# A change to a kernel

A Trainium2 kernel in raw Bass. Each change is traced through the code before it is run; then its result is given, and at the end why.

## The inputs

From the reference program:

~~~python
D_MODEL = 2048
BATCH = 1
SEQ = 256
DEPTH = 2
CHUNK = 64
N_MEM = 256
HEAD_DIM = 64
A_HEADS = 16
A_LEFT_CHUNKS = 8
A_BAND = (A_LEFT_CHUNKS + 1) * CHUNK
REL_CLIP = 128
B_HEADS = 16
B_KV_HEADS = 2
B_GROUP = B_HEADS // B_KV_HEADS
B_WINDOW = 128
B_LEFT_CHUNKS = B_WINDOW // CHUNK - 1
ROPE_THETA = 10000.0
A_W = A_HEADS * HEAD_DIM
B_QW = B_HEADS * HEAD_DIM
B_KW = B_KV_HEADS * HEAD_DIM
ATT_IN = 3 * A_W + B_QW + 2 * B_KW
ATT_OUT = A_W + B_QW
D_RNN = D_MODEL
RNN_BLOCKS = 16
RNN_BLOCK_W = D_RNN // RNN_BLOCKS
RNN_CONV = 4
LRU_C = 8.0
XA_HEADS = 4
XA_HEAD_DIM = 128
XA_W = XA_HEADS * XA_HEAD_DIM
D_FF = 5632
FFN_CONV = 3
EPS = 1e-6
N_ATT = (DEPTH + 1) // 2
N_REC = DEPTH // 2
kernel_name = "hybrid_chunked_relpos_swa_sink_rglru_convffn"
~~~

The reference program's inputs, by name, type and shape:

~~~text
x: float32 [1, 256, 2048]
mem: float32 [1, 256, 2048]
att_norm: float32 [1, 2048]
att_w_in: float32 [1, 2048, 4352]
att_a_qnorm: float32 [1, 64]
att_a_knorm: float32 [1, 64]
att_a_relbias: float32 [1, 16, 257]
att_b_qnorm: float32 [1, 64]
att_b_knorm: float32 [1, 64]
att_b_sinks: float32 [1, 16]
att_w_out: float32 [1, 2048, 2048]
rec_norm: float32 [1, 2048]
rec_w_in: float32 [1, 2048, 4096]
rec_conv_w: float32 [1, 4, 2048]
rec_conv_b: float32 [1, 2048]
rec_gate_a_w: float32 [1, 16, 128, 128]
rec_gate_a_b: float32 [1, 2048]
rec_gate_x_w: float32 [1, 16, 128, 128]
rec_gate_x_b: float32 [1, 2048]
rec_lambda: float32 [1, 2048]
rec_w_out: float32 [1, 2048, 2048]
mem_norm: float32 [2048]
xa_norm: float32 [2, 2048]
xa_wq: float32 [2, 2048, 512]
xa_wkv: float32 [2, 2048, 1024]
xa_qnorm: float32 [2, 128]
xa_knorm: float32 [2, 128]
xa_wo: float32 [2, 512, 2048]
ffn_norm: float32 [2, 2048]
ffn_w_up: float32 [2, 2048, 11264]
ffn_conv_w: float32 [2, 3, 11264]
ffn_conv_b: float32 [2, 11264]
ffn_w_down: float32 [2, 5632, 2048]
~~~

## The kernel

This version passes the check below. Parts that the changes do not touch are left out, as marked.

~~~python
import concourse.bass as bass
from concourse import mybir
from contextlib import ExitStack
import numpy as np
P = 128
D_MODEL, SEQ, N_MEM = 2048, 256, 256
KT = D_MODEL // P
TT = SEQ // P
CHUNK, HEAD_DIM = 64, 64
A_HEADS, B_HEADS, B_KV_HEADS, REL_CLIP = 16, 16, 2, 128
XA_HEADS, XA_DIM = 4, 128
XA_W = XA_HEADS * XA_DIM
A_W = A_HEADS * HEAD_DIM
D_FF = 5632
FT = D_FF // P
X_PARTS = (0, 1, 2, 4, 6, 8, 12, 16)
EPS = 1e-6
LRU_C = 8.0
SLOTS = 4
UE = 1024
COLS = 512
NEG = -1e30
SQ = 32
TOK_DOWN = FT // 2
X_TURNS = {8: (0, 0), 9: (0, 1), 10: (1, 0), 11: (1, 1)}
U_FULL = KT // 2
U_BLOCK = KT // 4
U_XA_OUT = XA_HEADS // 4
U_DOWN = FT // 4
N_BLOCKS = D_MODEL // (2 * P)
N_TOK = 8 * U_FULL + U_FULL // 2
N_MEMP = 4 * U_FULL
N_OUT = N_BLOCKS * U_BLOCK
N_XQ, N_XO = 2 * XA_HEADS, N_BLOCKS * U_XA_OUT
N_UP, N_DOWN = FT * U_BLOCK, N_BLOCKS * U_DOWN
N_REC = 16 * U_BLOCK
OUT1_ORDER = [(0, 0), (0, 1), (0, 2), (1, 0), (1, 1), (1, 2), (2, 0), (2, 1), (2, 2), (0, 3), (1, 3), (2, 3)]
WOVEN = [("x", 0), ("x", 1), ("x", 2), ("x", 3), ("x", 4), ("u", 0), ("x", 5), ("u", 1), ("x", 6), ("u", 2), ("x", 7), ("u", 3),
         ("u", 4), ("u", 5), ("u", 6), ("u", 7)]
U_UP = 2 * (KT // 2)
VALUE_AT, GATE_AT = 5, 13
HALO, RUN = 4, 4 + CHUNK
UP_ITER = FT // 4
MOVES = 16 * 16
FIRST_UNITS = [(b, u) for u in range(U_FULL - 2) for b in range(2)] + [(b, u) for b in range(2) for u in (U_FULL - 2, U_FULL - 1)]
FIRST_SQUARES = {1: (0,), 2: (1,), 3: (2, 3), 4: (4,), 5: (5, 6), 6: (7,)}
FIRST_ADDS = {5: ((0, 2, 2),), 7: ((4, 6, 2),), 8: ((0, 4, 2),), 9: ((0, 1, 1),)}
# ... lines 48 to 58 stand in the diff
        self.sem, self.n, self.i, self.per, self.at = sem, 0, None, 0, 0
    def mark(self, ins):
        ins.then_inc(self.sem, 1)
        self.n += 1
        return self.n
    def need(self, eng, n):
        eng.wait_ge(self.sem, n if self.i is None else n + self.i * self.per)
    def link(self, eng, ins):
        self.need(eng, self.mark(ins))
    def enter(self, i, per):
        self.i, self.per, self.at = i, per, self.n
    def leave(self, times):
        assert self.n - self.at == self.per, (self.n - self.at, self.per)
        self.i, self.n = None, self.at + self.per * times
def trunk(nc, t):
    F, R = mybir.dt.float32, mybir.dt.float32r
    ALU, ACT, X = mybir.AluOpType, mybir.ActivationFunctionType, mybir.AxisListType.X
    ctx = ExitStack()
    with ctx:
        top = [(nc.sbuf_base + 63) // 64 * 64]
        def at(name, offset, shape, dt=F):
            return nc.alloc_sbuf_tensor_at(name, [P] + shape, dt, offset=offset)
        def size(shape):
            n = 4
            for s in shape:
                n *= s
            return (n + 31) // 32 * 32
        def sb(name, shape, dt=F):
            o = top[0]
            top[0] += size(shape)
            return at(name, o, shape, dt)
        def sem(name):
            return ctx.enter_context(nc.semaphore(name))
        XT = top[0]
        xT = sb("xT", [KT, SEQ])
        XG = top[0]
        xg_hl = sb("xg_hl", [KT, 2, SEQ], R)
        xg_hi, xg_lo = xg_hl[:, :, 0, :], xg_hl[:, :, 1, :]
        raw = sb("raw", [SLOTS, UE])
        w_hi = sb("w_hi", [SLOTS, UE], R)
        w_lo = sb("w_lo", [SLOTS, UE], R)
        AR = top[0]
        a_hl = sb("a_hl", [FT, 2, SEQ], R)
        a_hi, a_lo = a_hl[:, :, 0, :], a_hl[:, :, 1, :]
        y_iter = at("y_iter", AR, [UP_ITER, 4, 2, SEQ])
        y_hl = y_iter[:, :, :, :, :].rearrange("p i k h n -> p (i k) h n")
        R1 = AR + size([KT, 2, SEQ])
        R2 = R1 + size([FT - KT, SEQ])
        FFN = top[0]
        UT, ZT = FFN, FFN + size([4, 4, RUN])
        u_t = sb("u_t", [4, 4, RUN])
        z_t = sb("z_t", [4, 4, RUN])
        y_up = at("y_up", UT, [TT, COLS])
        u_dn = at("u_dn", UT, [TT, 4, 4, SQ])
        z_dn = at("z_dn", ZT, [4, TT, 4, SQ])
        kmem = [at("kmem0", FFN, [XA_HEADS, N_MEM]), sb("kmem1", [XA_HEADS, N_MEM])]
        vmem = [at("vmem0", FFN + 4096, [TT, XA_W]), sb("vmem1", [TT, XA_W])]
        kmem_tok = [at("kmem_tok0", FFN, [TT, XA_W]), at("kmem_tok1", FFN + 2 * size([4, 4, RUN]), [TT, XA_W])]
        acc = sb("acc", [SEQ])
        rb = at("rb", top[0], [TT, P])
        u_sum = at("u_sum", top[0], [COLS])
        sq = sb("sq", [SEQ])
        r_bc = sb("r_bc", [SEQ])
        ident = sb("ident", [P])
        ones = sb("ones", [P])
        gains = sb("gains", [7, KT])
        fconv = sb("fconv", [FT * 2 * 4])
        rconst = sb("rconst", [KT, 8])
        c2 = sb("c2", [KT])
        c8 = sb("c8", [KT])
        hgain = sb("hgain", [6])
        neg_half = sb("neg_half", [16])
        r_tok = sb("r_tok", [8, TT])
        v_tok = sb("v_tok", [TT])
        assert top[0] <= nc.sbuf_usable_end, (top[0], nc.sbuf_usable_end)
        memT = at("memT", FFN, [KT, N_MEM])
        qT = at("qT", R1, [8, SEQ])
        kT = at("kT", R1 + 8192, [8, SEQ])
        bqT = at("bqT", R1 + 16384, [8, SEQ])
        bkT = at("bkT", R1 + 24576, [B_KV_HEADS, SEQ])
        bv = at("bv", R1 + 26624, [TT, P])
        small = R1 + 27648
        ss = at("ss", small, [16])
        rq = at("rq", small + 64, [2, 16])
        neg_max = at("neg_max", small + 192, [2, 8])
        sums = at("sums", small + 256, [2, 8])
        sink_e = at("sink_e", small + 320, [2, 8])
        sinks = at("sinks", small + 384, [4, 8])
        rsum = at("rsum", small + 512, [8])
        lam = at("lam", small + 576, [6, KT])
        v = at("v", R2, [TT, A_W])
        O0 = R2 + 8192
        o_hl = [at("o_hl0", O0, [8, 2, SEQ], R), at("o_hl1", R1, [8, 2, SEQ], R)]
        y_tok = at("y_tok", O0, [2, TT, COLS])
        y_sq = at("y_sq", O0 + 8192, [TT, COLS])
        y_rot = at("y_rot", O0 + 12288, [TT, COLS])
        x_sq_first = at("x_sq_first", O0, [KT // 2, 2 * SEQ])
        mask = at("mask", O0 + 16384, [SEQ + P])
        rope_t = at("rope_t", O0 + 16384 + 1536, [4, TT, HEAD_DIM])
        rope_g = y_rot[:, 0, 0:4 * HEAD_DIM].rearrange("p (a d) -> p a d", a=4)
        assert O0 + 16384 + 1536 + 2048 <= FFN
        probs = at("probs", XG, [2, 3 * COLS])
        probsT = at("probsT", XG + 12288, [3 * COLS])
        bv2 = at("bv2", XG + 24576, [TT, B_KV_HEADS, 2, HEAD_DIM])
        bias_at = [at("bias0", FFN + 2 * size([4, 4, RUN]), [3 * COLS]), at("bias1", XG + 12288 + 6144, [3 * COLS])]
        mem_sq = [at("mem_sq0", FFN + 4096, [TT, XA_W]), vmem[1]]
        xq = at("xq", R1, [XA_HEADS, SEQ])
        xq_sq = at("xq_sq", R1 + 4096, [XA_HEADS, SEQ])
        xp = at("xp", R1 + 8192, [XA_HEADS, TT, N_MEM])
        xpT = at("xpT", R1 + 16384, [XA_HEADS, 2, SEQ])
        xs = at("xs", R1 + 24576, [8, XA_HEADS, TT])
        x_sq = {name: at(f"x_sq_{name}", AR + 16384 if name == "out0" else R2 + 20480, [4, SEQ])
                for name in ("out0", "xo0", "out1", "xo1")}
        c_buf = at("c_buf", R1, [4, SEQ + 3])
        xr = at("xr", R1 + 4160, [4, SEQ])
        r_gate = at("r_gate", R1 + 8256, [4, SEQ])
        i_gate = at("i_gate", R1 + 12352, [4, SEQ])
        h_rec = at("h_rec", R1 + 16448, [4, SEQ])
        sqrt_t = at("sqrt_t", R1 + 20544, [4, SEQ])
        a_rec = at("a_rec", R2, [4, SEQ])
        u_rec = at("u_rec", R2 + 4096, [4, SEQ])
        g_rec = at("g_rec", R2 + 8192, [4, SEQ])
        gate_w = at("gate_w", R2 + 12288, [2, 4, P])
# ... lines 182 to 188 stand in the diff
        cross = at("cross", AR + size([FT - 1, 2, SEQ]), [2, SEQ])
        ps = ctx.enter_context(nc.psum_tensor("ps", [P, 8, COLS], F))
        raw_full = [sem(f"raw_full{s}") for s in range(SLOTS)]
        hi_done, lo_done, pe_unit = sem("hi_done"), sem("lo_done"), sem("pe_unit")
        gains_in, table_in, bias_in = sem("gains_in"), sem("table_in"), sem("bias_in")
        half_in, hi_half, ident_in = sem("half_in"), sem("hi_half"), sem("ident_in")
        mem_in = [sem(f"mem_in{j}") for j in range(4)]
        x_in = [sem(f"x_in{i}") for i in range(len(X_PARTS) - 1)]
        gate_w_in, fconv_in = sem("gate_w_in"), sem("fconv_in")
        ones_ready, rope_ready, bias_ok = sem("ones_ready"), sem("rope_ready"), sem("bias_ok")
        mem_hi, mem_lo, xg_h, xg_l = sem("mem_hi"), sem("mem_lo"), sem("xg_h"), sem("xg_l")
        first_sq, first_used = sem("first_sq"), sem("first_used")
        xsq_ready, xsq_used, acc_ready, ssq_ps = sem("xsq_ready"), sem("xsq_used"), sem("acc_ready"), sem("ssq_ps")
        var_ready, rtok_ready = sem("var_ready"), sem("rtok_ready")
        rb_ready, rbc_ps, rbc_ready = sem("rb_ready"), sem("rbc_ps"), sem("rbc_ready")
        tok_free, mem_free, ysq_ready, yvar_ready = sem("tok_free"), sem("mem_free"), sem("ysq_ready"), sem("yvar_ready")
        yrq_ready, yn_ready, yT_ps, yT_done = sem("yrq_ready"), sem("yn_ready"), sem("yT_ps"), sem("yT_done")
        s_even, s_ps, s_used, nmax_ready = sem("s_even"), sem("s_ps"), sem("s_used"), sem("nmax_ready")
        exp_done, prob_ready, bv2_ready = sem("exp_done"), sem("prob_ready"), sem("bv2_ready")
        pT_ps, pT_act, o_ps, o_done = sem("pT_ps"), sem("pT_act"), sem("o_ps"), sem("o_done")
        o_hi = sem("o_hi")
        proj_free = sem("proj_free")
        xq_ready, xs_ps, xvar_ready, xrq_ready, xqsq_ready = sem("xq_ready"), sem("xs_ps"), sem("xvar_ready"), sem("xrq_ready"), sem("xqsq_ready")
        xf_ready, xe_done, xp_ready, xpT_ps = sem("xf_ready"), sem("xe_done"), sem("xp_ready"), sem("xpT_ps")
        xpT_done, xo_ps, xo_hi, xo_lo = sem("xpT_done"), sem("xo_ps"), sem("xo_hi"), sem("xo_lo")
        up_out, zt_ready, ut_in, halo_done = sem("up_out"), sem("zt_ready"), sem("ut_in"), sem("halo_done")
        tap_done, mid_done, conv_done, gelu_done = sem("tap_done"), sem("mid_done"), sem("conv_done"), sem("gelu_done")
        g_ready, g_hi, g_lo = sem("g_ready"), sem("g_hi"), sem("g_lo")
        pad_ready, rtap_done, tap_ready, xr_ready = sem("pad_ready"), sem("rtap_done"), sem("tap_ready"), sem("xr_ready")
        cross_ready, u_scaled, c_scaled, g_scaled = sem("cross_ready"), sem("u_scaled"), sem("c_scaled"), sem("g_scaled")
        gates_ps, r_ready, i_ready, t_ready = sem("gates_ps"), sem("r_ready"), sem("i_ready"), sem("t_ready")
        a_ready, sqrt_ready, ix_ready, m_ready = sem("a_ready"), sem("sqrt_ready"), sem("ix_ready"), sem("m_ready")
        u_ready, h_ready, gp_ready = sem("u_ready"), sem("h_ready"), sem("gp_ready")
        ry_ready, ry_hi, ry_lo = sem("ry_ready"), sem("ry_hi"), sem("ry_lo")
        sp_exp, sp_done = sem("sp_exp"), sem("sp_done")
        xz_ready, x_tok_in, tile_ps, tile_done = sem("xz_ready"), sem("x_tok_in"), sem("tile_ps"), sem("tile_done")
        dn_out, dz_ready, du_in, dt_ps = sem("dn_out"), sem("dz_ready"), sem("du_in"), sem("dt_ps")
        out_done = sem("out_done")
        form_made, form_hi, form_lo = sem("form_made"), sem("form_hi"), sem("form_lo")
        t_loaded = [sem(f"t_loaded{s}") for s in range(2)]
        t_added = [sem(f"t_added{s}") for s in range(2)]
        wsum_ready, p1_out, sum_done = sem("wsum_ready"), sem("p1_out"), sem("sum_done")
        chains = {n: Chain(sem(f"{n}_self")) for n in ("act", "dve", "pool")}
        first = {}
        c = 0
        for name, n in (("tok", N_TOK), ("mem", N_MEMP), ("out0", N_OUT), ("xq0", N_XQ), ("xo0", N_XO), ("up0", N_UP), ("down0", N_DOWN),
                        ("rec", N_REC), ("out1", N_OUT), ("xq1", N_XQ), ("xo1", N_XO), ("up1", N_UP), ("down1", N_DOWN)):
            first[name] = c
            assert c % SLOTS == 0
            c += n
        N_UNITS = c
        LAST, SPLITS, RAW_OF = [], [], {}
        c, n = first["down1"], 0
        for q in range(2):
            for kind, u in LAST_ORDER[q]:
                LAST.append((q, kind, u, first["down1"] + len(SPLITS), n))
                if kind == "c":
                    SPLITS += [("w", c), ("w", c + 1)]
                else:
                    SPLITS += [("w", c), ("h", c + 1), ("t", n, 0), ("t", n, 1)]
                    RAW_OF[n] = c
                    n += 1
                c += 2
        assert c == N_UNITS
        END = first["down1"] + len(SPLITS)
        SPLIT_OF = {x[1]: first["down1"] + j for j, x in enumerate(SPLITS) if x[0] != "t"}
        WSUM_SPLIT = {(x[1], x[2]): first["down1"] + j for j, x in enumerate(SPLITS) if x[0] == "t"}
        SUM_BEFORE = {SPLIT_OF[c]: n for n, c in RAW_OF.items()}
        ADDS_AT = {e + b + SLOTS: (2 * q + b, e + b) for q, kind, u, e, _ in LAST if u == TOK_DOWN - 1 for b in range(2)}
        SUMS_FROM = [max(e for e, x in ADDS_AT.items() if x[0] == 1) + 1, WSUM_SPLIT[2 * PAIRED - 1, 1] + SLOTS]
        SUMS_AT = {SUMS_FROM[q] + j: (q, j) for q in range(2) for j in range(3)}
        fblock = {}
        n = 0
        for name, k in (("out0", N_BLOCKS), ("xo0", N_BLOCKS), ("down0", 4), ("rec", 16), ("out1", N_BLOCKS),
                        ("xo1", N_BLOCKS), ("down1", N_BLOCKS)):
            fblock[name] = n
            n += k
        cblock = {"rec": 0}
        ATT, MEM, XA0, FFN0, REC, XA1, FFN1 = range(7)
        GAIN = {MEM: 0, ATT: 1, REC: 2, XA0: 3, XA1: 4, FFN0: 5, FFN1: 6}
        XG_BEFORE = {ATT: 0, XA0: KT, FFN0: 2 * KT, REC: 3 * KT, XA1: 4 * KT, FFN1: 5 * KT}
        TOK = ["aq", "aq", "ak", "ak", "bkv", "bq", "bq", "av", "av"]
        TOK_FIRST = [U_FULL * b for b in range(5)] + [U_FULL * b + U_FULL // 2 for b in range(4, 8)]
        TOK_LAST = [f - 1 for f in TOK_FIRST[1:]] + [N_TOK - 1]
        TOK_LAST[0] = FIRST_UNITS.index((0, U_FULL - 1))
        TOK_UNITS = FIRST_UNITS + [(b, u) for b in range(2, len(TOK)) for u in range(TOK_LAST[b] - TOK_FIRST[b] + 1)]
        NEW_TILES = {FIRST_UNITS.index((0, u)): (2 * u, 2 * u + 1) for u in range(U_FULL)}
        NORMED = [b for b, kind in enumerate(TOK) if kind != "av"]
        EVAC = TOK_LAST
        TURN = [EVAC[b] + (4 if kind[0] == "a" else 6) + (b == 1) for b, kind in enumerate(TOK)]
        MEM_SPLIT = 3 * U_FULL
        STATS_AT = {ATT: U_FULL + 3, MEM: 5 * U_FULL}
        MEM_BLOCKS = ["k0", "v0", "k1", "v1"]
        BEFORE = [0, 1, 2, 3]
        BETWEEN = []
        for n in (4, 4, 4, 4, 4, 3, 3, 2):
            f = (BETWEEN[-1][2] or BETWEEN[-1][1])[-1] + 1 if BETWEEN else 4
            BETWEEN.append([[f], [f + 1], list(range(f + 2, f + n))])
        MEM_EVAC = {1: 0, 3: 1, 5: 2}
        KEYS_TURNED = {1: 0, 6: 1}
        assert BETWEEN[7][2] == [] and BETWEEN[7][1] == [31]
        def part_of(k):
            return sum(k >= e for e in X_PARTS[1:])
        def times(k, i, per):
            return k if i is None else k + i * per
        def split_hi(act, c, i=None, per=0):
            s = c % SLOTS
            act.wait_ge(raw_full[s], times(16 * (c // SLOTS + 1), i, 16 * (per // SLOTS)))
            if c >= SLOTS:
                act.wait_ge(pe_unit, times(c - SLOTS + 1, i, per))
            nc.scalar.activation(w_hi[:, s, :], raw[:, s, :], ACT.Copy).then_inc(hi_done, 1)
        def split_lo(dve, c, i=None, per=0):
            s = c % SLOTS
            dve.wait_ge(hi_done, times(c + 1, i, per))
            nc.vector.tensor_tensor(w_lo[:, s, :], raw[:, s, :], w_hi[:, s, :].bitcast(F),
                                    ALU.subtract).then_inc(lo_done, 1)
        def last_hi(act, e):
            s, x = e % SLOTS, SPLITS[e - first["down1"]]
            cols = slice(COLS if x[0] == "h" else 0, UE)
            if x[0] == "t" and x[2] == 0:
                act.wait_ge(t_added[x[1] % 2], 32 * (x[1] // 2 + 1))
# ... lines 310 to 316 stand in the diff
            act.wait_ge(pe_unit, e - SLOTS + 1)
            nc.scalar.activation(w_hi[:, s, cols], src, ACT.Copy).then_inc(hi_done, 1)
        def last_lo(dve, e):
# ... lines 320 to 326 stand in the diff
            nc.vector.tensor_tensor(w_lo[:, s, cols], src, w_hi[:, s, cols].bitcast(F), ALU.subtract).then_inc(lo_done, 1)
        def feature_unit(pe, c, k0, nk, hi, lo, bank, start, stop, middle=None):
            s = c % SLOTS
            pe.wait_ge(lo_done, c + 1)
            for k in range(nk):
                if middle and k == nk // 2:
                    middle()
                w = slice(k * P, (k + 1) * P)
                for q, (a, b) in enumerate(((w_hi, hi), (w_hi, lo), (w_lo, hi))):
                    last = nc.tensor.matmul(ps[:, bank, 0:SEQ], a[:, s, w], b[:, k0 + k, :],
                                            start=start and k == 0 and q == 0, stop=stop and k == nk - 1 and q == 2)
            last.then_inc(pe_unit, 1)
        def pair_part(pe, c, k0, ks, x, bank, start, stop, i=None, per=0, ready=None, done=True):
            s = c % SLOTS
            pe.wait_ge(lo_done, times(c + 1, i, per))
            for k in ks:
                xk = k0 + k - ks[0]
                if ready:
                    ready(xk)
                both = x[:, xk, :, :].rearrange("p a n -> p (a n)")
                for m in range(2):
                    w = slice((2 * k + m) * P, (2 * k + m + 1) * P)
                    nc.tensor.matmul(ps[:, bank + m, :], w_hi[:, s, w], both, start=start and k == ks[0],
                                     stop=False, skip_group_check=True)
                for m in range(2):
                    w = slice((2 * k + m) * P, (2 * k + m + 1) * P)
                    last = nc.tensor.matmul(ps[:, bank + m, SEQ:2 * SEQ], w_lo[:, s, w], x[:, xk, 0, :], start=False,
                                            stop=stop and k == ks[-1], skip_group_check=True)
            if done:
                last.then_inc(pe_unit, 1)
        def pair_unit(pe, c, k0, x, bank, start, stop, i=None, per=0, ready=None):
            pair_part(pe, c, k0, range(4), x, bank, start, stop, i, per, ready)
        def sum_part(pe, c, ks, x, bank, ready, done=True):
            s = c % SLOTS
            pe.wait_ge(lo_done, c + 1)
            for k in ks:
                ready(k)
                for m in range(2):
                    w = slice((2 * k + m) * P, (2 * k + m + 1) * P)
                    for q, (a, b) in enumerate(((w_hi, 0), (w_hi, 1), (w_lo, 0))):
                        last = nc.tensor.matmul(ps[:, bank + m, 0:SEQ], a[:, s, w], x[:, k, b, :],
                                                start=k == 0 and q == 0, stop=k == XA_HEADS - 1 and q == 2)
            if done:
                last.then_inc(pe_unit, 1)
        def token_unit(pe, c, k0, nk, hi, lo, bank, start, stop, ready=None, bank_free=None, i=None, per=0):
            s, n = c % SLOTS, UE // nk
            if c == 0:
                pe.wait_ge(hi_half, 1)
            else:
                pe.wait_ge(hi_done, times(c + 1, i, per))
            for k in range(nk):
                if ready:
                    ready(k0 + k)
                if c == 0 and k == 1:
                    pe.wait_ge(hi_done, 1)
                for tt in range(TT):
                    if bank_free and k == 0:
                        bank_free(tt)
                    for q, a in enumerate((hi, lo)):
                        nc.tensor.matmul(ps[:, bank + tt, 0:n], a[:, k0 + k, tt * P:tt * P + P], w_hi[:, s, k * n:k * n + n],
                                         start=start and k == 0 and q == 0, stop=False)
            pe.wait_ge(lo_done, times(c + 1, i, per))
            for k in range(nk):
                for tt in range(TT):
                    last = nc.tensor.matmul(ps[:, bank + tt, 0:n], hi[:, k0 + k, tt * P:tt * P + P], w_lo[:, s, k * n:k * n + n],
                                            start=False, stop=stop and k == nk - 1)
            last.then_inc(pe_unit, 1)
        def by_chunk(x):
            return x.rearrange("p (q t) -> p q t", t=TT)
        def by_tile_order(x):
            return x.rearrange("p (t q) -> p q t", t=TT)
        def stat_cols(n):
            return ps[:, 3 if n in (FFN0, FFN1) else 7, COLS - TT:COLS]
        def stats_pe(pe, n):
            pe.wait_ge(acc_ready, n + 1)
            for tt in range(TT):
                last = nc.tensor.matmul(stat_cols(n)[:, tt:tt + 1], acc[:, tt * P:(tt + 1) * P], ones[:, 0:1],
# ... lines 404 to 431 left out
        def sum_squares(pool, src, tiles):
            ch = chains["pool"]
            for tile in tiles:
                x = src[:, tile, :]
# ... lines 436 to 444 left out
        def _(sp):
# ... lines 446 to 454 left out
            half = UE // 2
            sp.dma_start(raw[:, 0, 0:half], t["w_stream"][0, :, 0:half]).then_inc(half_in, 16)
            x_part(0)
            sp.dma_start(raw[:, 0, half:UE], t["w_stream"][0, :, half:UE]).then_inc(raw_full[0], 16)
# ... lines 459 to 465 left out
            for c in range(SLOTS, 4 * SLOTS):
                sp.wait_ge(lo_done, c - SLOTS + 1)
# ... lines 468 to 474 left out
            def units(c0, c1):
                with sp.Fori(c0 // SLOTS, c1 // SLOTS) as i:
                    for s in range(SLOTS):
                        sp.wait_ge(lo_done, i * SLOTS + (s + 1 - SLOTS))
# ... lines 479 to 490 left out
            def sums_first(n):
                c, z = RAW_OF[n], n % 2
                if n >= 2:
                    sp.wait_ge(lo_done, WSUM_SPLIT[n - 2, 0] + 1)
                    sp.wait_ge(wsum_ready, 2 * (n - 2) + 1)
                sp.dma_start(t_in[:, z, 0:COLS], t["w_stream"][c, :, 0:COLS]).then_inc(t_loaded[z], 16)
                sp.dma_start(t_in[:, z, COLS:UE], t["w_stream"][c + 1, :, COLS:UE]).then_inc(t_loaded[z], 16)
            for n in range(2):
                sums_first(n)
            for c in range(first["down1"], N_UNITS):
                old = c - SLOTS
                sp.wait_ge(lo_done, SPLIT_OF.get(old, old) + 1)
# ... lines 503 to 507 left out
                if c - 1 in RAW_OF.values():
                    sp.dma_start(raw[:, c % SLOTS, COLS:UE], t["w_stream"][c, :, COLS:UE]).then_inc(raw_full[c % SLOTS], 16)
# ... lines 510 to 557 left out
        def _(pe):
            def transposes(nb):
# ... lines 560 to 568 left out
                for ft in range(B_KV_HEADS if kv else 4):
                    for tt in range(TT):
                        src = y_sq[:, tt, ft * P:(ft + 1) * P] if kv else y_tok[:, nb % 2, tt, ft * P:(ft + 1) * P]
                        last = nc.tensor.transpose(ps[:, aux + ft // 2, (ft % 2) * SEQ + tt * P:(ft % 2) * SEQ + (tt + 1) * P],
                                                   src, ident[:, :])
# ... lines 574 to 622 left out
            def turn(g):
# ... lines 624 to 628 left out
                for o in range(4):
                    for e, src in enumerate((8 + o, 2 * o, 2 * o + 1)):
                        n = 3 * o + e
                        last = nc.tensor.transpose(ps[:, 3 + n // 4, (n % 4) * P:(n % 4 + 1) * P], pb[:, src * P:(src + 1) * P],
# ... lines 633 to 786 left out
            def last_section():
# ... lines 788 to 799 left out
                def paired(u, e, n):
                    j = n % PAIRED
                    first_cols, second_cols = slice(0, COLS), slice(COLS, UE)
# ... lines 803 to 807 left out
                    if j % 2 == 0:
                        pe.wait_ge(form_lo, min(n // 2, PAIRED // 2 - 1) + 1)
# ... lines 810 to 818 left out
                    for x, products in enumerate(work):
# ... lines 820 to 822 left out
                        pe.wait_ge(lo_done, e + x + 1)
                        for cols, form, bank in products:
                            last = product(e + x, cols, form, bank, False, j == PAIRED - 1 and bank >= 4, True)
                        last.then_inc(pe_unit, 1)
                pe.wait_ge(proj_free, fblock["down1"] + 2)
                for q, kind, u, e, n in LAST:
# ... lines 829 to 831 left out
                    begin, end = u == PAIRED, u == TOK_DOWN - 1
# ... lines 833 to 839 left out
                pe.wait_ge(lo_done, c + 1)
# ... lines 841 to 911 left out
        def _(act):
# ... lines 913 to 931 left out
            A(w_hi[:, 0, 0:UE // 2], raw[:, 0, 0:UE // 2], ACT.Copy).then_inc(hi_half, 1)
            x_tile(1)
            act.wait_ge(raw_full[0], 16)
            A(w_hi[:, 0, UE // 2:UE], raw[:, 0, UE // 2:UE], ACT.Copy).then_inc(hi_done, 1)
# ... lines 936 to 939 left out
            for c in range(N_TOK):
# ... lines 941 to 944 left out
                if c in EVAC:
# ... lines 946 to 952 left out
                    for tt in range(TT):
                        src, cols = ps[:, 2 * (b % 2) + tt, :], COLS
                        if TOK[b] == "bkv":
                            ch.link(act, A(bv[:, tt, :], src[:, P:2 * P], ACT.Copy, scale=r_tok[:, ATT, tt:tt + 1]))
                            cols = P
                        dst = y_tok[:, nb % 2, tt, 0:cols] if b in NORMED else v[:, tt, (b - 7) * COLS:(b - 6) * COLS]
                        last = A(dst, src[:, 0:cols], ACT.Copy, scale=r_tok[:, ATT, tt:tt + 1])
# ... lines 960 to 971 left out
                for nb, b in enumerate(NORMED):
                    if c == TURN[b] + 1:
                        act.wait_ge(yT_ps, nb + 1)
                        aux = 4 + 2 * (nb % 2)
                        for e in range(1 if TOK[b] == "bkv" else 2):
                            src = ps[:, aux + e, :]
# ... lines 978 to 984 left out
                            last = A(flat(dst), src, ACT.Copy, scale=gain)
# ... lines 986 to 1050 left out
            def out_section(name):
                units, c0, n = UNITS[name], first[name], AFTER[name]
                def body(i, c0, b0):
                    for pos in range(4 * units):
# ... lines 1055 to 1059 left out
                        if q is not None:
                            act.wait_ge(xsq_used, times(SQ_BEFORE[name] + b0 + q, i, 4))
                            act.wait_ge(proj_free, times(fblock[name] + b0 + q + 3, i, 4))
                            for m in range(2):
                                k = 2 * (b0 + q) + m
                                dst = xg_hi[:, k, :] if i is None else flat(xg_hi[:, bass.ds(i * 8 + k, 1), :])
                                src = xT[:, k, :] if i is None else flat(xT[:, bass.ds(i * 8 + k, 1), :])
                                A(dst, src, ACT.Copy, scale=column(gains_flat, GAIN[n] * KT + k, i, 8)).then_inc(xg_h, 1)
# ... lines 1068 to 1279 left out
            for e in range(first["down1"] + SLOTS, END):
# ... lines 1281 to 1290 left out
                if pos - 1 in FORMS_AT:
                    b = FORMS_AT.index(pos - 1)
# ... lines 1293 to 1296 left out
        def _(dve):
            ch = chains["dve"]
            V = nc.vector
            def low(dst, src, gain, hi, count):
                V.scalar_tensor_tensor(dst, src, gain, hi.bitcast(F), ALU.mult, ALU.subtract).then_inc(count, 1)
# ... lines 1302 to 1307 left out
            def x_add(at, x, n):
                src = x_sq_first[:, x:x + n, :]
                dve.wait_ge(first_sq, x + n)
                V.tensor_tensor(x_sq_first[:, at:at + n, :], x_sq_first[:, at:at + n, :], src, ALU.add).then_inc(first_used, 1)
# ... lines 1312 to 1483 left out
            def out_section(name):
                units, c0, n = UNITS[name], first[name], AFTER[name]
                def body(i, c0, b0):
                    if i is not None:
                        ch.enter(i, 4)
                    for pos in range(4 * units):
# ... lines 1490 to 1500 left out
                        if q is not None:
                            dve.wait_ge(proj_free, times(fblock[name] + b0 + q + 3, i, 4))
                            for m in range(2):
                                k = 2 * (b0 + q) + m
                                dve.wait_ge(xg_h, times(XG_BEFORE[n] + k + 1, i, 8))
                                if i is None:
                                    dst, src, hi = xg_lo[:, k, :], xT[:, k, :], xg_hi[:, k, :]
                                else:
                                    dst, src, hi = (flat(z[:, bass.ds(i * 8 + k, 1), :]) for z in (xg_lo, xT, xg_hi))
                                low(dst, src, column(gains_flat, GAIN[n] * KT + k, i, 8), hi, xg_l)
# ... lines 1511 to 1596 left out
                                y_up[:, tt, :].rearrange("p (c j) -> p c j", j=SQ)).then_inc(zt_ready, 1)
            def conv(l, i, back, half, tiles):
                b = 2 * (l * UP_ITER - back) + half
                if tiles[0] == 0:
                    dve.wait_ge(halo_done, times(b + 1, i, 2))
                for j, count in ((1, mid_done), (0, conv_done)):
                    for m in tiles:
                        dve.wait_ge(tap_done if j else mid_done, times(4 * b + m + 1, i, 8))
                        y = chunks(y_tile(half, m - 4 * back, i))
                        V.scalar_tensor_tensor(y, u_t[:, :, m, HALO - 2 + j:RUN - 2 + j], column(fconv, 4 * (4 * (1 - half) + m) - 32 * back + j, i, 32),
                                               y, ALU.mult, ALU.add).then_inc(count, 1)
            def product(l, i, back):
                b = l * UP_ITER - back
                dve.wait_ge(conv_done, times(8 * b + 8, i, 8))
                dve.wait_ge(gelu_done, times(b + 1, i, 1))
                gate, value = (pair_tiles(y_hl[:, :, half, :], -4 * back, 4, i, 4) for half in range(2))
                V.tensor_tensor(value, value, gate, ALU.mult).then_inc(g_ready, 1)
            def value_lo(l, i, back):
                dve.wait_ge(g_hi, times(l * UP_ITER - back + 1, i, 1))
                V.tensor_tensor(pair_tiles(a_lo, -4 * back, 4, i, 4), pair_tiles(y_hl[:, :, 1, :], -4 * back, 4, i, 4),
                                pair_tiles(a_hi, -4 * back, 4, i, 4).bitcast(F), ALU.subtract).then_inc(g_lo, 1)
            def value_slot(l, i, u):
                if isinstance(i, int) and i == UP_ITER:
                    if u == VALUE_AT:
                        conv(l, i, 1, 1, range(4))
                    if u == VALUE_AT + 1:
                        product(l, i, 1)
                    if u == VALUE_AT + 2:
                        value_lo(l, i, 1)
                    return
                if u in (VALUE_AT, VALUE_AT + 1):
                    x = 2 * (u - VALUE_AT)
                    conv(l, i, 1, 1, (x, x + 1))
                if u == VALUE_AT + 2:
                    product(l, i, 1)
                if u == VALUE_AT + 4:
                    value_lo(l, i, 1)
            def up_section(l):
                c0 = first[f"up{l}"]
                def body(i, turns={}):
                    for u in range(8 if i is None else 0, U_UP):
                        split_lo(dve, c0 + u + SLOTS, i, U_UP)
                        if u in turns:
                            x_turn(*turns[u])
                        if u % 8 == 7:
                            up_turn(l, i, u // 8)
                        if u < 10 and i is not None:
                            value_slot(l, i, u)
                        if u in (GATE_AT, GATE_AT + 1):
                            x = 2 * (u - GATE_AT)
                            conv(l, i, 0, 0, (x, x + 1))
                if l:
                    dve.wait_ge(xsq_used, SQ_BEFORE["xo1"] + N_BLOCKS + 1)
                body(None, X_TURNS if l else {})
                body(1)
                if l:
                    dve.wait_ge(x_tok_in, MOVES)
                with dve.Fori(2, UP_ITER) as i:
                    body(i)
            def x_turn(tt, half):
                ks = slice(half * KT // 2, (half + 1) * KT // 2)
                V.transpose(x_turned[:, :, tt, ks, :].rearrange("p a k j -> p k a j"),
                            xT[:, ks, tt * P:(tt + 1) * P].rearrange("p k (a i) -> p k a i", a=4)).then_inc(xz_ready, 1)
            def tile_adds(n):
                for tt in range(TT):
                    x = x_tok[:, n, tt, :]
                    V.tensor_tensor(x, x, ps[:, 2 * (n % 2) + tt, :], ALU.add).then_inc(tile_done, 1)
            def forms(b):
                ch.link(dve, V.tensor_tensor(a_f[:, 4 * b:4 * b + 4, :, 0, :],
                                              a_hi[:, 4 * b:4 * b + 4, :].rearrange("p k (t n) -> p k t n", t=TT).bitcast(F),
                                              a_lo[:, 4 * b:4 * b + 4, :].rearrange("p k (t n) -> p k t n", t=TT).bitcast(F), ALU.add))
                a11, a21, a12, a22 = (s_f[:, 2 * b:2 * b + 2, f, 0, :] for f in range(4))
                s1, s2, s3, s4 = (s_f[:, 2 * b:2 * b + 2, f, 1, :] for f in range(4))
                ch.link(dve, V.tensor_tensor(s1, a21, a22, ALU.subtract))
                ch.link(dve, V.tensor_tensor(s2, s1, a11, ALU.subtract))
                V.tensor_tensor(s3, a11, a21, ALU.subtract)
                V.tensor_tensor(s4, a12, s2, ALU.add).then_inc(form_made, 1)
# ... lines 1674 to 1683 stand in the diff
            def product_sums(q, part):
                n0, n1 = 2 * q, 2 * q + 1
                if part == 0:
                    dve.wait_ge(p1_out, q + 1)
                    ch.link(dve, V.tensor_tensor(x_tok[:, n0, 0, :], x_tok[:, n0, 0, :], u_sum[:, :], ALU.add))
                    ch.link(dve, V.tensor_tensor(u_sum[:, :], u_sum[:, :], ps[:, 6, :], ALU.add))
                    ch.link(dve, V.tensor_tensor(x_tok[:, n1, 0, :], x_tok[:, n1, 0, :], u_sum[:, :], ALU.subtract))
                if part == 1:
                    ch.link(dve, V.tensor_tensor(u_sum[:, :], u_sum[:, :], ps[:, 7, :], ALU.add))
                    V.tensor_tensor(x_tok[:, n0, 1, :], x_tok[:, n0, 1, :], u_sum[:, :], ALU.add)
                    ch.link(dve, V.tensor_tensor(x_tok[:, n1, 1, :], x_tok[:, n1, 1, :], u_sum[:, :], ALU.subtract))
                if part == 2:
                    x = x_tok[:, n1, :, :]
                    ins = V.tensor_tensor(x, x, ps[:, 5, :].unsqueeze(1).to_broadcast([P, TT, COLS]), ALU.add)
                    ins.then_inc(sum_done, 1)
                    dve.wait_ge(sum_done, q + 1)
            def last_section():
                c0 = first["down1"]
                for e in range(c0 + SLOTS, END + SLOTS):
                    pos = e - SLOTS - c0
                    if e in SUMS_AT:
                        q, part = SUMS_AT[e]
                        dve.wait_ge(pe_unit, WSUM_SPLIT[PAIRED * (q + 1) - 1, 1] + 1)
                        product_sums(q, part)
                    if e in ADDS_AT and ADDS_AT[e][0] < 3:
                        n, done = ADDS_AT[e]
                        dve.wait_ge(pe_unit, done + 1)
                        tile_adds(n)
                    if e in SUM_BEFORE:
                        weight_sums(SUM_BEFORE[e])
                    if e < END:
                        last_lo(dve, e)
                    if pos < 9:
                        value_slot(1, UP_ITER, pos)
                    if pos in FORMS_AT:
                        forms(FORMS_AT.index(pos))
                    if pos - 1 in FORMS_AT:
                        b = FORMS_AT.index(pos - 1)
                        dve.wait_ge(form_hi, b + 1)
                        V.tensor_tensor(s_hl[:, 2 * b:2 * b + 2, :, 1, :].rearrange("p a f n -> p (a f) n"),
                                        s_f[:, 2 * b:2 * b + 2, :, 1, :].rearrange("p a f n -> p (a f) n"),
                                        s_hl[:, 2 * b:2 * b + 2, :, 0, :].rearrange("p a f n -> p (a f) n").bitcast(F), ALU.subtract).then_inc(form_lo, 1)
                for tt in range(TT):
                    dve.wait_ge(tile_ps, tt + 1)
                    x = x_tok[:, 3, tt, :]
                    V.tensor_tensor(x, x, ps[:, 2 + tt, :], ALU.add).then_inc(tile_done, 1)
            def rec_block(i, q):
                dve.wait_ge(cross_ready, times(cblock["rec"] + q + 1, i, 4))
                if q in (2, 3) and i is not None:
                    dve.wait_ge(ry_ready, i)
                part = 2 * (q % 2)
                dst = g_rec[:, part:part + 2, :] if q in (2, 3) else c_buf[:, part:part + 2, 3:3 + SEQ]
                V.tensor_tensor(dst, cross[:, :, :], ps[:, part:part + 2, 0:SEQ], ALU.add).then_inc(proj_free, 1)
                if q in (1, 3):
                    dve.wait_ge(proj_free, times(fblock["rec"] + q + 3, i, 4))
                    dst = g_rec[:, :, :] if q == 3 else c_buf[:, :, 3:3 + SEQ]
                    V.tensor_tensor(dst, dst, r_bc[:, :].unsqueeze(1).to_broadcast([P, 4, SEQ]),
                                    ALU.mult).then_inc(g_scaled if q == 3 else c_scaled, 1)
            def rec_taps(i, j):
                for m in range(4):
                    if j == 2:
                        dve.wait_ge(rtap_done, times(m + 1, i, 4))
                    else:
                        dve.wait_ge(tap_ready, times(4 * (1 - j) + m + 1, i, 8))
                    V.scalar_tensor_tensor(xr[:, m, :], c_buf[:, m, j:j + SEQ], column(rconst_flat, 8 * m + j, i, 32),
                                           xr[:, m, :], ALU.mult, ALU.add).then_inc(tap_ready if j else xr_ready, 1)
            def rec_scan(i, u):
                a, s, x = flat(a_rec[:, :, :]), flat(sqrt_t[:, :, :]), flat(u_rec[:, :, :])
                if u == 9:
                    dve.wait_ge(a_ready, times(4, i, 4))
                    dve.wait_ge(sqrt_ready, times(1, i, 1))
                    if i is not None:
                        dve.wait_ge(ry_lo, i)
                    V.scalar_tensor_tensor(x, a, 1.0, s, ALU.add, ALU.mult).then_inc(m_ready, 1)
                    dve.wait_ge(ix_ready, times(1, i, 1))
                    dve.wait_ge(m_ready, times(1, i, 1))
                    V.tensor_tensor(x, x, flat(i_gate[:, :, :]), ALU.mult).then_inc(u_ready, 1)
# ... lines 1761 to 1854 left out
        def _(pool):
# ... lines 1856 to 1957 left out
            def last_section():
                for n, c in RAW_OF.items():
                    z = n % 2
                    pool.wait_ge(t_loaded[z], 32 * (n // 2 + 1))
                    for h in range(2):
                        pool.dma_start(t_in[:, z, h * COLS:(h + 1) * COLS], t["w_stream"][c + 1, :, 0:COLS],
                                       accum_op=ALU.add).then_inc(t_added[z], 16)
            def gate_load(i):
                src = t["gate_w"][:, 0, :, :, :] if i is None else t["gate_w"][:, bass.ds(i, 1), :, :, :].rearrange("p q w m n -> p (q w) m n")
                pool.dma_start(gate_w[:, :, :, :], src).then_inc(gate_w_in, 16)
# ... lines 1968 to 1989 left out
def _stream(inp):
# ... lines 1991 to 2009 left out
    for l in range(2):
# ... lines 2011 to 2022 left out
        if l:
            down = down[[TOK_DOWN * (2 * q + b) + u for q in range(2) for _, u in LAST_ORDER[q] for b in range(2)]]
# ... lines 2025 to 2081 left out
~~~

## The check

Each version is built for the chip and then run in the instruction-level simulator with its race detector on. The run must end, and the outputs must be finite and agree with the reference within bounds. A version can fail by a data race, a semaphore race, a deadlock, NaN or inf, wrong values, a read of memory that it has not written, or a refusal by the build. The simulator fills memory that was never written with NaN and refuses most reads of bytes that still belong to an earlier tile.

## Change 1, to the kernel above

~~~diff
--- before.py
+++ after.py
@@ -48,11 +48,11 @@
 MEM_SUMS = {1: (0,), 2: (1, 2), 3: (3,)}
 XO_BANK = (0, 4, 2, 6, 0, 2, 0, 2)
 UP_BANK = (4, 6)
-PAIRED = 6
-LAST_ORDER = [[("c", u) for u in range(6, 11)] + [x for j in range(4) for x in (("s", j), ("c", 11 + 2 * j), ("c", 12 + 2 * j))]
-              + [("s", 4), ("c", 19), ("s", 5), ("c", 20), ("c", 21)],
-              [("c", u) for u in range(6, 9)] + [x for j in range(6) for x in (("s", j), ("c", 9 + 2 * j), ("c", 10 + 2 * j))] + [("c", 21)]]
-FORMS_AT = [0, 2, 10]
+PAIRED = 8
+LAST_ORDER = [[("c", u) for u in range(8, 13)] + [x for j in range(7) for x in (("s", j), ("c", 13 + j))]
+              + [("s", 7), ("c", 20), ("c", 21)],
+              [("c", u) for u in range(8, 11)] + [x for j in range(8) for x in (("s", j), ("c", 11 + j))] + [("c", u) for u in range(19, 22)]]
+FORMS_AT = [0, 2, 11, 22]
 XQ_ORDER = [(0, 0), (1, 0), (0, 1), (2, 0), (1, 1), (3, 0), (2, 1), (3, 1)]
 class Chain:
     def __init__(self, sem):
@@ -182,7 +182,7 @@
         x_turned = at("x_turned", AR + size([FT - 9, 2, SEQ]), [4, TT, KT, SQ])
         x_tok = at("x_tok", XT, [4, TT, COLS])
         t_in = at("t_in", FFN + 2 * size([4, 4, RUN]), [2, UE])
-        t_raw = at("t_raw", XG + size([PAIRED, 4, 2, P]), [2, UE])
+        t_raw = at("t_raw", ZT, [UE])
         s_f = at("s_f", XG, [PAIRED, 4, 2, P])
         s_hl = at("s_hl", XG, [PAIRED, 4, 2, P], R)
         a_f = s_f[:, :, :, :, :].rearrange("p a (k t) h n -> p (a k) t h n", t=TT)
@@ -310,7 +310,7 @@
                 src = t_in[:, x[1] % 2, :]
             elif x[0] == "t":
                 act.wait_ge(wsum_ready, 2 * x[1] + 2)
-                src = t_raw[:, x[1] % 2, :]
+                src = t_raw[:, :]
             else:
                 act.wait_ge(raw_full[x[1] % SLOTS], 16 * (x[1] // SLOTS + 1))
                 src = raw[:, x[1] % SLOTS, cols]
@@ -320,7 +320,7 @@
             s, x = e % SLOTS, SPLITS[e - first["down1"]]
             cols = slice(COLS if x[0] == "h" else 0, UE)
             if x[0] == "t":
-                src = (t_raw if x[2] else t_in)[:, x[1] % 2, :]
+                src = t_raw[:, :] if x[2] else t_in[:, x[1] % 2, :]
             else:
                 src = raw[:, x[1] % SLOTS, cols]
             dve.wait_ge(hi_done, e + 1)
@@ -1674,10 +1674,12 @@
             def weight_sums(n):
                 c, z = RAW_OF[n], n % 2
                 b21, b22 = (raw[:, x % SLOTS, COLS:UE] for x in (c, c + 1))
-                t1, t2, t4 = t_in[:, z, 0:COLS], t_raw[:, z, 0:COLS], t_raw[:, z, COLS:UE]
+                t1, t2, t4 = t_in[:, z, 0:COLS], t_raw[:, 0:COLS], t_raw[:, COLS:UE]
                 for x in (c, c + 1):
                     dve.wait_ge(raw_full[x % SLOTS], 16 * (x // SLOTS + 1))
                 dve.wait_ge(t_added[z], 32 * (n // 2 + 1))
+                if n:
+                    dve.wait_ge(lo_done, WSUM_SPLIT[n - 1, 1] + 1)
                 V.tensor_tensor(t2, t1, b22, ALU.add).then_inc(wsum_ready, 1)
                 dve.wait_ge(wsum_ready, 2 * n + 1)
                 V.tensor_tensor(t4, t2, b21, ALU.add).then_inc(wsum_ready, 1)
~~~

### Trace

1. Hunks in order.
 - Constants: `PAIRED` goes from 6 to 8, `LAST_ORDER` is rewritten, and `FORMS_AT` becomes [0, 2, 11, 22]. These drive `SPLITS`, `RAW_OF`, `WSUM_SPLIT`, `SUMS_AT` and `ADDS_AT`.
 - `t_raw` moves from the tail of XG, two slots, to ZT, one slot of `[UE]`. `s_f` and `s_hl` grow with `PAIRED`.
 - `last_hi` and `last_lo` read `t_raw[:, :]`.
 - `weight_sums` writes the single slot, and waits `lo_done >= WSUM_SPLIT[n - 1, 1] + 1` for n > 0.

2. Does each quarter cover every u once? For q=0: c 8..12, then s0 c13 up to s6 c19, then s7 c20 c21. That is 14 c and 8 s, or 22 = `TOK_DOWN`. For q=1: c 8..10, s0 c11 up to s7 c18, c 19..21, again 22. The c count advances 2·22·2 = 88 = `N_DOWN`, so `assert c == N_UNITS` holds. `_stream` reorders by the same list, so stream and consumer agree.

3. Group bounds: `begin, end = u == PAIRED, u == TOK_DOWN - 1`. In both quarters c8 is first and c21 last, so the first and last writers of the c banks stay at the ends. The paired banks use `j == PAIRED - 1 and bank >= 4` with j = n % 8, so the last is s7. The start flags are in omitted lines.

4. Space. XG holds `xg_hl`, 16·2·256·4 = 32768 bytes. `s_f` is 8·4·2·128·4 = 32768, an exact fit; the old `t_raw` at XG+24576 would have overlapped it, but it has left. The new `t_raw` takes 4096 bytes of ZT's 4352. `t_in` starts at FFN + 2·4352, just behind ZT, so the two do not meet.

5. `forms(b)` fills `a_f[:, 4b:4b+4]` and `s_f[:, 2b:2b+2]`. Four entries give b = 0..3, tiles 0..15, which are exactly u 0..7. Could forms(3) overwrite XG that the up section still reads? Before any forms, `last_lo` at pos 0 waits `hi_done` for e = c0+4, whose `last_hi` waited `pe_unit >= c0+1`. By then all up1 units are complete, so the readers of `xg` are finished.

6. Do the forms arrive before the matmuls? In q=0 relative splits: five c take 0..9; s_j starts at 10+6j: s0 10, s2 22, s4 34, s6 46, s7 52; c20 is 56, c21 is 58, 59. PE waits `form_lo >= min(n // 2, 3) + 1`: s0 wants 1, s2 wants 2, s4 wants 3, s6 wants 4. The low parts are issued at pos 1, 3, 12, 23. Pos 23 splits e = c0+27, which needs `pe_unit` through relative unit 23 only. Unit 46 is later, so no cycle forms. For q=1, n//2 is 4..7 and the minimum holds it at 4, already met.

7. Single-slot `t_raw`: could weight_sums(n) overwrite data still being split? The readers are `last_hi` and `last_lo` of ("t", n-1, 1). The low split waits `hi_done`, then increments `lo_done` on completion. The new wait covers that exact index. Trip n=1: `WSUM_SPLIT[0, 1]` = c0+13, so it waits for c0+14. weight_sums(1) runs at e = c0+16, after `last_lo(c0+13)` was issued on the same queue, so the wait can be met.
 Middle trip n=8: q=1 starts at 60 and s0 at 66, while `WSUM_SPLIT[7, 1]` is 55. Last, n=15: s7 at 108, previous second sum split at 105. Always earlier.

8. Within the slot, `t4` reads `t2` after `wsum_ready >= 2n + 1`, and the scalar split waits `2n + 2`. Both halves are therefore written under the new name before the scalar split reads them. All operands are fp32 SBUF, legal for VectorE. The Trainium skill says same-engine program order does not make a read-after-write safe on VectorE; here each reuse has a semaphore.

9. Who used ZT last? `z_t` belongs to the up turns, `z_dn` to the down turns that the printed counts place in down0. weight_sums(0) runs at e = c0+10, pos 6. At pos 5 `value_slot` runs `conv(1, 11, 1, 1, ...)`: b = 2·(11−1)+1 = 21, and `halo_done` is awaited at 21+1+22 = 44, the last of 2·22 halves. It also waits `tap_done` for all four tiles, and those taps read `u_t`. So the vector queue has passed the completion of the last `u_t` before it writes ZT. The step from `ut_in` (the move out of `z_t`) to `halo_done` is in omitted lines; the names and the data dependence support it.

10. Raw ring with denser s units: RAW_OF is now spaced by 4 raw units. Loading c waits for the low split of c−4, which can itself be a RAW_OF unit. The old order already had that spacing once (s4, c19, s5). Lines 503 to 507 decide the extra waits. `sums_first(n)` waits for the first t split of n−2 and for its `wsum_ready`; both depend on earlier loads. Where sums_first is called for n >= 2 is left out. RAW_OF[n+2] is now 8 units after RAW_OF[n] instead of at least 10, and weight_sums(n+2) precedes the low split that loading RAW_OF[n+2]+4 awaits. A call within 11 units of RAW_OF[n] still works.

11. Final sums. q=0: `ADDS_AT` is 62 and 63, `SUMS_FROM[0]` 64, so sums at 64..66. q=1's s0 is at 66, and the sums precede `last_lo(66)` on the queue, so PE cannot use the low part of split 66 before those sums are issued. Printed lines do not show the wait on `sum_done`, but the ordering point is the same kind as before. q=1: s7's t1 is 111, `SUMS_FROM[1]` 115, sums at 115..117, while `END` is 120. The c adds come at 122, after the sums as in the old order. The wait `WSUM_SPLIT[PAIRED * (q + 1) - 1, 1]` indexes n = 7 and 15, both present.

12. Timing of the late tiles: u 20 and 21 use tiles 40..43, written by `value_lo` at pos 7, while the matmuls come at splits 56 and later. The early c 8..12 use tiles 16..25, long finished.

13. Weighing: no printed line yields a certain fault. The riskiest new access is the `t2` write into ZT and its reuse; the `halo_done` wait at 44 closes the first, the added `lo_done` wait the reuse. Remaining doubt sits in omitted load code. The forecast is a pass.

Verdict before the run: it passes the check (chance of passing: 83 in 100).

### Result

The version passed the check. It also gave the right result on a Trainium2 chip.

## Why change 1 passed

A near version failed with a data race:

~~~text
RaceCondition: Single-core race (core 0)
WRITE(t_raw_134) without proper synchronization with prior op WRITE(t_in_133) that updates t_loaded0 to 48, but this WRITE only waited on t_loaded0 >= 32. The prior op is SDMA packets on HWDGE queue of SP (qSPDynamicHW) engines 0,1,2,3,4,5,6,7,8,9,10,11,12,13,14,15 (#752 on engine 0).
Prior Instruction I-380 :  SP DMACopy wait:S[wsum_ready]>=1 out=[dt.float32@t_in_133_set:[[2048, 128], [1, 512]]] in=[dt.float32@in_w_stream_set+94109696:[[1024, 128], [1, 512]]] queue=qSPDynamicHW mode=Copy oob_is_err=True cce_op=AluOpType.bypass single_packet=False ant_dge_precooked=True  update:S[t_loaded0]+=16
[cut]
~~~

From that version to this one:

~~~diff
--- before.py
+++ after.py
@@ -183,5 +183,5 @@
         x_tok = at("x_tok", XT, [4, TT, COLS])
         t_in = at("t_in", FFN + 2 * size([4, 4, RUN]), [2, UE])
-        t_raw = at("t_raw", ZT, [2, UE])
+        t_raw = at("t_raw", ZT, [UE])
         s_f = at("s_f", XG, [PAIRED, 4, 2, P])
         s_hl = at("s_hl", XG, [PAIRED, 4, 2, P], R)
@@ -311,5 +311,5 @@
             elif x[0] == "t":
                 act.wait_ge(wsum_ready, 2 * x[1] + 2)
-                src = t_raw[:, x[1] % 2, :]
+                src = t_raw[:, :]
             else:
                 act.wait_ge(raw_full[x[1] % SLOTS], 16 * (x[1] // SLOTS + 1))
@@ -321,5 +321,5 @@
             cols = slice(COLS if x[0] == "h" else 0, UE)
             if x[0] == "t":
-                src = (t_raw if x[2] else t_in)[:, x[1] % 2, :]
+                src = t_raw[:, :] if x[2] else t_in[:, x[1] % 2, :]
             else:
                 src = raw[:, x[1] % SLOTS, cols]
@@ -1675,8 +1675,10 @@
                 c, z = RAW_OF[n], n % 2
                 b21, b22 = (raw[:, x % SLOTS, COLS:UE] for x in (c, c + 1))
-                t1, t2, t4 = t_in[:, z, 0:COLS], t_raw[:, z, 0:COLS], t_raw[:, z, COLS:UE]
+                t1, t2, t4 = t_in[:, z, 0:COLS], t_raw[:, 0:COLS], t_raw[:, COLS:UE]
                 for x in (c, c + 1):
                     dve.wait_ge(raw_full[x % SLOTS], 16 * (x // SLOTS + 1))
                 dve.wait_ge(t_added[z], 32 * (n // 2 + 1))
+                if n:
+                    dve.wait_ge(lo_done, WSUM_SPLIT[n - 1, 1] + 1)
                 V.tensor_tensor(t2, t1, b22, ALU.add).then_inc(wsum_ready, 1)
                 dve.wait_ge(wsum_ready, 2 * n + 1)
~~~

The move could most easily have broken at the border of ZT and `t_in`. `size([4, 4, RUN])` is 4·4·68·4 = 4352 bytes, so ZT begins at FFN + 4352 and `t_in` at FFN + 8704, that is ZT + 4352. `t_raw = at("t_raw", ZT, [UE])` is 4096 bytes and ends 256 bytes short.

The near version's `[2, UE]` is 8192 bytes: slot 1 covers ZT + 4096 to ZT + 8192 and lies over `t_in` slot 0. The message shows it. I-380 waits `wsum_ready` >= 1, which is `2 * (n - 2) + 1` for n = 2, writes 512 columns of `t_in`, and takes `t_loaded0` from 32 to 48. The other write, to `t_raw`, is ordered only after 32; it is likely `weight_sums(1)` into slot 1 (the message gives no index). No printed wait orders it with the load for n = 2.

With one slot, reuse depends on `dve.wait_ge(lo_done, WSUM_SPLIT[n - 1, 1] + 1)`, which holds each sum until the previous one has been split. A one-slot version without that wait was not run. In the original kernel `t_raw` lay in XG, away from `t_in`.

The deciding rule comes from the code's offsets; the message reports the unordered pair.

The trace in hindsight. The forecast was right, and step 4 decided it: 4096 bytes in 4352, with `t_in` just behind. Step 7 closes the reuse.

Step 11 is false in "Printed lines do not show the wait on `sum_done`": `product_sums` prints `dve.wait_ge(sum_done, q + 1)`, before `last_lo(66)`. Step 10's "spaced by 4 raw units" fails between quarters, where n = 7 to 8 is 12 and n to n + 2 is 16, not 8. Step 4's "the old `t_raw` at XG+24576 would have overlapped" is false: with `PAIRED` at 8 the old expression gives XG + 32768, on `raw`.

Steps 3, 9 and 10 rested on left-out lines: start flags, `ut_in` to `halo_done` and the last use of `z_dn`, and the `sums_first` calls. The pass settles these for this build.

To carry over. When a buffer is moved into a region sized for another tile, add its bytes for every slot against the next buffer's offset; when slots are cut to one, find the wait that holds each rewrite until the last reader is done.
